# A change to a kernel

A Trainium2 kernel in Tile. Each change is traced through the code before it is run; then its result is given, and at the end why.

## The inputs

From the reference program:

~~~python
D_MODEL = 1024
BATCH = 1
SEQ = 1024
DEPTH = 1
D_MIX = 1024
POOL_WINDOWS = (2, 4, 8, 16)
POOL_WIDTH = 512
POOL_GROUP = POOL_WIDTH // len(POOL_WINDOWS)
N_HEADS = 8
N_KV_HEADS = 2
HEAD_DIM = 64
ATTN_WIDTH = N_HEADS * HEAD_DIM
KV_WIDTH = N_KV_HEADS * HEAD_DIM
N_IDX_HEADS = 8
IDX_DIM = 64
TOPK_MAX = 256
ROPE_THETA = 10000.0
Q_BLOCK = 128
EPS = 1e-6
SPLITS = (POOL_WIDTH, POOL_WIDTH, ATTN_WIDTH, KV_WIDTH, KV_WIDTH, ATTN_WIDTH,
          N_IDX_HEADS * IDX_DIM, IDX_DIM, N_IDX_HEADS)
D_IN_PROJ = 2888
kernel_name = "hybrid_pool_dsa_parallel_heads"
_drawn_inputs = setup_inputs
def setup_inputs(seed: int = 0) -> dict:
    key = jax.random.key(seed)
    ks = jax.random.split(key, 12)
    f32 = jnp.float32
    x = jax.random.normal(ks[0], (BATCH, SEQ, D_MODEL), f32)
    c = jax.random.normal(ks[1], (BATCH, D_MODEL), f32)
    norm_w = 1.0 + 0.1 * jax.random.normal(ks[2], (DEPTH, D_MODEL), f32)
    w_ada = jax.random.normal(ks[3], (DEPTH, D_MODEL, 3 * D_MODEL), f32) * D_MODEL ** -0.5
    b_ada = 0.01 * jax.random.normal(ks[4], (DEPTH, 3 * D_MODEL), f32)
    w_in = jax.random.normal(ks[5], (DEPTH, D_MODEL, D_IN_PROJ), f32) * D_MODEL ** -0.5
    q_norm_w = 1.0 + 0.1 * jax.random.normal(ks[6], (DEPTH, HEAD_DIM), f32)
    k_norm_w = 1.0 + 0.1 * jax.random.normal(ks[7], (DEPTH, HEAD_DIM), f32)
    w_pool = jax.random.normal(ks[8], (DEPTH, len(POOL_WINDOWS), POOL_GROUP, POOL_GROUP), f32) * POOL_GROUP ** -0.5
    pool_scale = 1.0 + 0.1 * jax.random.normal(ks[9], (DEPTH, POOL_WIDTH), f32)
    w_out = jax.random.normal(ks[10], (DEPTH, D_MIX, D_MODEL), f32) * D_MIX ** -0.5
    return {"x": x, "c": c, "norm_w": norm_w, "w_ada": w_ada, "b_ada": b_ada,
            "w_in": w_in, "q_norm_w": q_norm_w, "k_norm_w": k_norm_w,
            "w_pool": w_pool, "pool_scale": pool_scale, "w_out": w_out}
def setup_inputs(seed=0):
    import zlib
    import numpy as np
    out = dict(_drawn_inputs(seed))
    spreads = {}
    factors = {'b_ada': 5.547, 'q_norm_w': 8.0, 'k_norm_w': 8.0}
    for name, (base, spread) in spreads.items():
        noise = np.random.default_rng([zlib.crc32(name.encode()), seed]).standard_normal(out[name].shape)
        drawn = base * np.exp(spread * noise) if base else spread * noise
        out[name] = __import__('jax').numpy.asarray(drawn.astype(out[name].dtype))
    for name, factor in factors.items():
        out[name] = (out[name] * factor).astype(out[name].dtype)
    return out
~~~

## The kernel

This version passes the check below.

~~~python
from contextlib import ExitStack
import concourse.bass as bass
import concourse.tile as tile
from concourse import mybir
from concourse._compat import with_exitstack
F32 = mybir.dt.float32
F32R = mybir.dt.float32r
BF16 = mybir.dt.bfloat16
U16 = mybir.dt.uint16
I32 = mybir.dt.int32
AF = mybir.ActivationFunctionType
OP = mybir.AluOpType
AX = mybir.AxisListType
PSUM = bass.MemoryType.PSUM
P = 128
S = 1024
NT = 8
NH = 8
TOPK = 256
EPS = 1e-6
NEG = -3.0e38
MASK_NEG = -1.0e30
KVW = 328
NBIG = 35
WBUF = 4
KEYS = 33 * P
WORDER = [0, 9, 10, 11, 12, 13, 14, 15, 16, 1, 2, 3, 4, 5, 6, 7, 8]
SEL_RATE = 1.2
PV_LAG = 2
LEAD_S = 2
LEAD_E = 1
KEY_RATE = 0.6
FILL_RATE = 0.75
SWAP16 = [(i + 16) % 32 for i in range(32)]
@with_exitstack
def hybrid_layer(ctx, tc, xT, cT, nwT, badaT, wada, wq3, wet, wkv, qnw, knw, wpool,
                 pscale, wout, cosT, sinT, cosS, sinS, wcnt, ident_in, rowk, outT):
    nc = tc.nc
    V, A, G, PE = nc.vector, nc.scalar, nc.gpsimd, nc.tensor
    ctx.enter_context(tc.manual_schedule())
    cp = ctx.enter_context(tc.tile_pool(name="const", bufs=1))
    sp = ctx.enter_context(tc.tile_pool(name="small", bufs=2))
    rp = ctx.enter_context(tc.tile_pool(name="ring", bufs=2))
    bp = ctx.enter_context(tc.tile_pool(name="big", bufs=NBIG))
    dp = ctx.enter_context(tc.tile_pool(name="spill", bufs=1, space=bass.MemoryType.DRAM))
    p1 = ctx.enter_context(tc.tile_pool(name="ps1", bufs=4, space=PSUM))
    p2 = ctx.enter_context(tc.tile_pool(name="ps2", bufs=2, space=PSUM))
    cnt = [0]
    def nm(s):
        cnt[0] += 1
        return f"{s}_{cnt[0]}"
    def big(dt=F32, w=1024, s="b"):
        return bp.tile([P, w], dt, tag="b", name=nm(s))
    def ring(tag, shape, dt, bufs, pool=None):
        return (pool or rp).tile(shape, dt, tag=tag, name=nm(tag), bufs=bufs)
    def load(src, w=1024):
        t = ring("ld", [P, w], F32, 2)
        nc.sync.dma_start(t, src)
        return t
    def stage(w=512, parts=P):
        return ring("st", [parts, w], F32, 3)
    def small(s, w, dt=F32, bufs=2):
        return sp.tile([P, w], dt, tag=s, name=nm(s), bufs=bufs)
    def bank(w=512):
        return p1.tile([P, w], F32, tag="m", name=nm("m"))
    def pair():
        return p2.tile([P, 1024], F32, tag="s", name=nm("s"))
    def const(shape, dt, src=None, s="c"):
        t = cp.tile(shape, dt, name=nm(s))
        if src is not None:
            nc.sync.dma_start(t, src)
        return t
    def mm(out, lhsT, rhs, start, stop):
        PE.matmul(out, lhsT, rhs, start=start, stop=stop)
    def split_pool(src, hi, lo):
        G.tensor_scalar(hi, src, 1.0, 1.0, op0=OP.mult, op1=OP.mult)
        G.tensor_tensor(lo, src, hi.bitcast(F32), op=OP.subtract)
    def split_act(src, hi, lo):
        A.copy(hi, src)
        V.tensor_tensor(lo, src, hi.bitcast(F32), op=OP.subtract)
    class Streams:
        def __init__(self):
            self.items = []
        def add(self, gen, rate=1.0):
            self.items.append([gen, rate, 0.0])
        def tick(self):
            for it in list(self.items):
                it[2] += it[1]
                while it[2] >= 1.0:
                    it[2] -= 1.0
                    if next(it[0], self) is self:
                        self.items.remove(it)
                        break
        def drain(self):
            while self.items:
                for it in self.items:
                    it[2] = 1.0 - it[1]
                self.tick()
    side = Streams()
    def run(main):
        for _ in main:
            settle()
            side.tick()
    late = []
    def settle():
        while late:
            late.pop(0)()
    def seq(*gens):
        for g in gens:
            yield from g
    def once(fn, *args):
        fn(*args)
        yield
    c_sb = const([P, 8], F32, cT)
    xt = []
    for j in range(NT):
        t = big(s="xt")
        nc.sync.dma_start(t, xT[j])
        xt.append(t)
        if j == 0:
            ident = const([P, P], F32, ident_in)
    nw_sb = const([P, 8], F32, nwT)
    bada_sb = const([P, 24], F32, badaT)
    ones = const([P, 1], F32)
    G.memset(ones, 1.0)
    eps_sb = const([P, 1], F32)
    G.memset(eps_sb, EPS)
    blk = const([P, 2], F32)
    G.memset(blk, 0.0)
    G.memset(blk[0:64, 0:1], 1.0)
    G.memset(blk[64:128, 1:2], 1.0)
    masks = {}
    for i in range(2):
        n = (i + 1) * P
        m = cp.tile([P, n], BF16, name=nm("mask"))
        G.memset(m, 0.0)
        G.affine_select(m[:, i * P:n], m[:, i * P:n], pattern=[[-1, P]], base=0, channel_multiplier=1,
                        compare_op=OP.is_ge, fill=MASK_NEG)
        masks[i] = m
    keys = const([P, KEYS], U16)
    def key(i):
        o = sum((q + 1) * P for q in range(2, i))
        return keys[:, o:o + (i + 1) * P]
    mod_sb = const([P, 24], F32)
    gs = const([P, 8], F32)
    scb = big(s="scb")
    rsb = big(s="rsb")
    def modulation(w, col):
        m = mod_sb[:, col:col + 1]
        V.scalar_tensor_tensor(w, w, 1.0, scb, op0=OP.mult, op1=OP.mult, accum_out=m)
        V.tensor_tensor(m, m, bada_sb[:, col:col + 1], op=OP.add)
    hhi, hlo = [], []
    whl, ada, q3 = {}, {}, {}
    def lead_loads(j):
        ada[j] = []
        for q in range(2):
            t = big(s="wa")
            nc.sync.dma_start(t, wada[2 * j + q])
            ada[j].append(t)
        if j % 2 == 0:
            q3[j // 2] = load(wq3[j // 2], 768)
    def lead_split(j):
        w = q3[j // 2][:, j % 2 * 384:(j % 2 + 1) * 384]
        whl[j] = (ring("wh", [P, 384], F32R, WBUF), ring("wl", [P, 384], F32R, WBUF))
        split_pool(w, *whl[j])
    def lead_mod(j):
        modulation(ada[j][0], 8 + j)
        V.scalar_tensor_tensor(gs[:, j:j + 1], mod_sb[:, 8 + j:9 + j], 1.0, nw_sb[:, j:j + 1],
                               op0=OP.add, op1=OP.mult)
        modulation(ada[j][1], j)
    def lead_hi(j, ps=None):
        xn = big(s="xn")
        hhi.append(big(F32R, s="hhi"))
        for c in ([slice(0, 512), slice(512, 1024)] if j == 0 else [slice(0, 1024)]):
            if ps is not None:
                V.tensor_tensor(xn[:, c], xt[j][:, c], ps[:, c], op=OP.mult)
            else:
                G.tensor_tensor(xn[:, c], xt[j][:, c], rsb[:, c], op=OP.mult)
            A.activation(xn[:, c], xn[:, c], AF.Identity, scale=gs[:, j:j + 1], bias=mod_sb[:, j:j + 1])
            A.copy(hhi[j][:, c], xn[:, c])
        return xn
    def lead_lo(j, xn):
        hlo.append(big(F32R, s="hlo"))
        V.tensor_tensor(hlo[j], xn, hhi[j].bitcast(F32), op=OP.subtract)
    acc3 = [pair(), pair()]
    acc3c = [bank(), bank()]
    def qcol(e, half):
        if e < 2:
            return acc3[e][:, half * 512:(half + 1) * 512]
        return acc3c[half]
    sc = const([P, 8], F32)
    A.activation(sc, c_sb, AF.Silu)
    warm = const([P, 1], F32)
    A.activation(warm, eps_sb, AF.Sqrt)
    ps_c = [bank(), bank()]
    for b in range(NT):
        PE.transpose(ps_c[b // 4][:, b % 4 * P:(b % 4 + 1) * P], sc[:, b:b + 1].to_broadcast([P, P]), ident)
    for b in range(2):
        V.tensor_copy(scb[:, b * 512:(b + 1) * 512], ps_c[b])
    acc = None
    for j in range(NT):
        sq = big(s="sq")
        A.activation(sq, xt[j], AF.Square)
        if acc is not None:
            V.tensor_tensor(acc, acc, sq, op=OP.add)
        else:
            acc = sq
    for j in range(3):
        lead_loads(j)
    lead_split(0)
    ps_r = bank(8)
    for b in range(NT):
        mm(ps_r[:, b:b + 1], acc[:, b * P:(b + 1) * P], ones, True, True)
    rs = const([P, 8], F32)
    lead_mod(0)
    A.activation(rs, ps_r, AF.Sqrt, scale=1.0 / 1024.0, bias=eps_sb)
    V.reciprocal(rs, rs)
    ps_b = pair()
    for b in range(NT):
        PE.transpose(ps_b[:, b * P:(b + 1) * P], rs[:, b:b + 1].to_broadcast([P, P]), ident)
    xn = lead_hi(0, ps_b)
    A.copy(rsb, ps_b)
    lead_split(1)
    lead_mod(1)
    wk, wkq = [], []
    def load_wk(t):
        n = len(range(3 * t, min(3 * t + 3, NT))) * KVW
        wkq.append((load(wkv[:, 3 * t * KVW:3 * t * KVW + n], n), n))
    def split_wk(t):
        w, n = wkq[t]
        hi, lo = big(F32R, n, "wkh"), big(F32R, n, "wkl")
        split_act(w, hi, lo)
        for q in range(n // KVW):
            wk.append((hi[:, q * KVW:(q + 1) * KVW], lo[:, q * KVW:(q + 1) * KVW]))
    for j in range(NT):
        nxt = None
        lead_lo(j, xn)
        if j + 1 < NT:
            nxt = lead_hi(j + 1)
        if j + 2 < NT:
            lead_split(j + 2)
            lead_mod(j + 2)
        if j + 3 < NT:
            lead_loads(j + 3)
        if 4 <= j < 7:
            load_wk(j - 4)
        if j >= 5:
            split_wk(j - 5)
        whi, wlo = whl[j]
        steps = [(whi, hhi[j], k, h) for k in range(1) for h in range(2)]
        order = [(k, h) for k in range(3) for h in range(2)]
        if j == 0:
            order = [(0, 0), (1, 0), (0, 1), (1, 1), (2, 0), (2, 1)]
        for k, half in order:
            wt, ht = ((whi, hhi[j]), (wlo, hhi[j]), (whi, hlo[j]))[k]
            for e in range(3):
                mm(qcol(e, half), wt[:, e * P:(e + 1) * P], ht[:, half * 512:(half + 1) * 512],
                   j == 0 and k == 0, j == NT - 1 and k == 2)
        xn = nxt
    tabs = {}
    for n, src in (("cos", cosT), ("sin", sinT)):
        tabs[n] = big(s=n)
        nc.sync.dma_start(tabs[n], src)
    cosS_sb = const([P, 8, 64], F32, cosS)
    sinS_sb = const([P, 8, 64], F32, sinS)
    rowk_sb = const([P, 18], F32, rowk)
    qnw_sb = const([P, 1], F32, qnw)
    knw_sb = const([P, 64], F32, knw)
    psc_sb = const([P, 4], F32, pscale)
    wcnt_sb = const([P, 4, 16], F32, wcnt)
    wp_sb = const([P, 4, P], F32, wpool)
    wt_load, wt_split = {}, {}
    def need_load(n):
        if n < 17 and n not in wt_load:
            wt_load[n] = load(wet[WORDER[n]])
    def need_split(c):
        n, kh = c // 2, c % 2
        if n < 17 and c not in wt_split:
            need_load(n)
            wt_split[c] = (ring("wh", [P, 512], F32R, WBUF), ring("wl", [P, 512], F32R, WBUF))
            split_pool(wt_load[n][:, kh * 512:(kh + 1) * 512], *wt_split[c])
    def etile(n, out_cb):
        ps = [bank(), bank()]
        for kh in range(2):
            need_split(2 * n + kh)
            need_split(2 * n + kh + 1)
            need_load(n + 1)
            for half in range(2):
                if half == 1:
                    need_split(2 * n + kh + 2)
                for jj in range(4):
                    j = 4 * kh + jj
                    whi, wlo = wt_split[2 * n + kh]
                    for k, (wt, ht) in enumerate(((whi, hhi[j]), (wlo, hhi[j]), (whi, hlo[j]))):
                        mm(ps[half], wt[:, jj * P:(jj + 1) * P], ht[:, half * 512:(half + 1) * 512],
                           j == 0 and k == 0, j == NT - 1 and k == 2)
                if kh == 1:
                    late.append(lambda half=half: out_cb(half, ps[half]))
                yield
    def rotate(x, n0):
        xs = x[:, n0:]
        n = S - n0
        cos_sb, sin_sb = tabs["cos"][:, n0:], tabs["sin"][:, n0:]
        sw = big(w=n, s="sw")
        V.stream_shuffle(sw, xs, SWAP16)
        yield
        G.tensor_tensor(xs, xs, cos_sb, op=OP.mult)
        G.tensor_tensor(sw, sw, sin_sb, op=OP.mult)
        yield
        V.tensor_tensor(xs, xs, sw, op=OP.add)
    def stack(x, ta, tb):
        A.copy(ta[0:64], x[0:64])
        A.copy(tb[64:128], x[64:128])
        V.tensor_tensor(ta[64:128], x[0:64], ta[0:64].bitcast(F32), op=OP.subtract)
        V.tensor_tensor(tb[0:64], x[64:128], tb[64:128].bitcast(F32), op=OP.subtract)
    def rope_rows(src, out):
        t2 = stage().rearrange("p (s d) -> p s d", s=8)
        s5 = src.rearrange("p s (a h i) -> p s a h i", a=2, h=2)
        t5 = t2.rearrange("p s (a h i) -> p s a h i", a=2, h=2)
        c5 = sinS_sb.rearrange("p s (a h i) -> p s a h i", a=2, h=2)
        for h in range(2):
            for aa in range(2):
                V.tensor_tensor(t5[:, :, aa, h, :], s5[:, :, aa, 1 - h, :], c5[:, :, aa, h, :], op=OP.mult)
        V.tensor_tensor(src, src, cosS_sb, op=OP.mult)
        for d in range(2):
            V.tensor_tensor(out[:, :, d, :], src, t2, op=OP.add)
    def dup_transpose(rows, hi, lo):
        ps = pair()
        for st in range(NT):
            PE.transpose(ps[:, st * P:(st + 1) * P], rows[:, st, :], ident)
        yield
        split_act(ps, hi, lo)
    vrow = big(s="vrow")
    krow = big(s="krow")
    kirow = stage()
    wi = const([P, 8, 8], F32)
    def key_value_rows():
        for st in range(NT):
            ps = bank(KVW)
            for j in range(NT):
                hi, lo = wk[j]
                for k, (ht, wt) in enumerate(((hhi[j], hi), (hlo[j], hi), (hhi[j], lo))):
                    mm(ps, ht[:, st * P:(st + 1) * P], wt, j == 0 and k == 0, j == NT - 1 and k == 2)
            def cb(st=st, ps=ps):
                A.copy(krow[:, st * P:(st + 1) * P], ps[:, 0:128])
                A.copy(vrow[:, st * P:(st + 1) * P], ps[:, 128:256])
                A.copy(kirow[:, st * 64:(st + 1) * 64], ps[:, 256:320])
                A.mul(wi[:, st, :], ps[:, 320:328], 0.125 * 8 ** -0.5)
            late.append(cb)
            if st >= 5:
                need_load(0)
            if st == 6:
                need_split(0)
            yield
    qi = []
    def index_queries(x):
        yield from rotate(x, 256)
        yield
        ta, tb = big(F32R, S - 256, "qi"), big(F32R, S - 256, "qi")
        stack(x[:, 256:], ta, tb)
        qi.extend((ta, tb))
        yield
    qi_x = []
    for e in range(3):
        x = big(s="qix")
        if e < 2:
            A.copy(x, acc3[e])
        else:
            for half in range(2):
                A.copy(x[:, half * 512:(half + 1) * 512], qcol(e, half))
        qi_x.append(x)
    def gate_mods():
        for b in range(NT):
            modulation(load(wada[16 + b]), 16 + b)
            yield
    side.add(seq(*[index_queries(x) for x in qi_x]), 1.4)
    side.add(gate_mods(), 1.0)
    run(key_value_rows())
    settle()
    x3 = big(s="qix")
    ki_hi, ki_lo = big(F32R, s="kih"), big(F32R, s="kil")
    kid = ring("kt", [P, S], F32, 2).rearrange("p (s t d) -> p s t d", s=8, t=2)
    side.add(once(rope_rows, kirow.rearrange("p (s d) -> p s d", s=8), kid))
    run(etile(0, lambda half, ps: A.copy(x3[:, half * 512:(half + 1) * 512], ps)))
    side.drain()
    side.add(seq(dup_transpose(kid.rearrange("p s t d -> p s (t d)"), ki_hi, ki_lo), index_queries(x3)))
    ga_d = dp.tile([P, 4, S], F32, name="ga_d")
    mixp_d = dp.tile([P, 4, S], F32, name="mixp_d")
    def gates(e):
        def cb(half, ps):
            t = stage()
            A.activation(t, ps, AF.Silu)
            late.append(lambda: nc.sync.dma_start(ga_d[:, e, half * 512:(half + 1) * 512], t))
        return etile(1 + e, cb)
    run(gates(0))
    side.drain()
    score = {}
    s23 = big(w=896, s="score")
    score[2], score[3] = s23[:, 0:384], s23[:, 384:896]
    for i in range(4, NT):
        score[i] = big(w=(i + 1) * P, s="score")
    def index_scores():
        for i in (7, 6, 5, 4, 3, 2):
            n = (i + 1) * P
            for h in range(NH):
                ps = pair()
                qh = qi[h][:, i * P - 256:(i + 1) * P - 256]
                for c0 in range(0, n, 512):
                    c1 = min(n, c0 + 512)
                    mm(ps[:, c0:c1], qh, ki_hi[:, c0:c1], True, False)
                    mm(ps[:, c0:c1], qh, ki_lo[:, c0:c1], False, True)
                r = ring("kt", [P, S], F32, 2)
                A.activation(r[:, :n], ps[:, :n], AF.Relu)
                if h == 0:
                    V.tensor_scalar(score[i], r[:, :n], wi[:, i, 0:1], None, op0=OP.mult)
                else:
                    V.scalar_tensor_tensor(score[i], r[:, :n], wi[:, i, h:h + 1], score[i],
                                           op0=OP.mult, op1=OP.add)
                yield
            d = score[i][:, i * P:n]
            G.affine_select(d, d, pattern=[[-1, P]], base=0, channel_multiplier=1,
                            compare_op=OP.is_ge, fill=NEG)
    side.add(seq(gates(1), gates(2)), 1.0 / 6)
    run(index_scores())
    side.drain()
    tiles = list(range(2, NT))
    on_act = (6, 7)
    nt = len(tiles)
    def selection():
        W = [(i + 1) * P for i in tiles]
        c0, neg, sgn, kc = (small(s, nt, bufs=1) for s in ("c0", "neg", "sgn", "kc"))
        for q, i in enumerate(tiles):
            A.activation(ring("junk", [P, W[q]], BF16, 2), score[i], AF.Sign,
                         accum_out=c0[:, q:q + 1])
        yield
        V.tensor_tensor(neg, c0, rowk_sb[:, 0:nt], op=OP.is_lt)
        V.tensor_scalar(sgn, neg, -2.0, 1.0, op0=OP.mult, op1=OP.add)
        V.tensor_tensor(kc, neg, rowk_sb[:, nt:2 * nt], op=OP.mult)
        V.tensor_tensor(kc, kc, rowk_sb[:, 2 * nt:3 * nt], op=OP.add)
        def magnitude(q, i):
            m = ring("kt", [P, W[q]], F32, 2)
            A.activation(m, score[i], AF.Relu, scale=sgn[:, q:q + 1])
            return m.bitcast(U16)
        for q, i in enumerate(tiles):
            m = magnitude(q, i)
            V.tensor_copy(key(i), m[:, 1::2])
            yield
        def bisect(nbits, out):
            a0 = tiles.index(on_act[0])
            x = small("x", nt)
            V.memset(x[:, 0:a0], float(1 << (nbits - 1)))
            V.memset(x[:, a0:nt], float(1 << (nbits - 1)) - 0.5)
            for b in range(nbits - 1, -1, -1):
                c = small("c", nt)
                for q, i in enumerate(tiles):
                    if i in on_act:
                        A.activation(ring("ajunk", [P, W[q]], BF16, 1), key(i), AF.Sign,
                                     bias=x[:, q:q + 1], scale=-1.0, accum_out=c[:, q:q + 1])
                    else:
                        V.tensor_scalar(ring("junk", [P, W[q]], BF16, 2), key(i), x[:, q:q + 1], None,
                                        op0=OP.is_lt, op1=OP.add, accum_out=c[:, q:q + 1])
                yield
                a, y = small("a", nt), small("y", nt)
                if b:
                    V.tensor_scalar(y, x, -float(1 << (b - 1)), None, op0=OP.add)
                    x = small("x", nt)
                else:
                    V.tensor_scalar(y[:, 0:a0], x[:, 0:a0], -1.0, None, op0=OP.add)
                    V.tensor_scalar(y[:, a0:nt], x[:, a0:nt], -0.5, None, op0=OP.add)
                    x = out
                V.tensor_tensor(a, c, kc, op=OP.is_le)
                V.scalar_tensor_tensor(x, a, float(1 << b), y, op0=OP.mult, op1=OP.add)
        th, tl = small("th", nt, bufs=1), small("tl", nt, bufs=1)
        yield from bisect(15, th)
        for q, i in enumerate(tiles):
            m = magnitude(q, i)
            w, k2 = ring("selw", [P, W[q]], U16, 2), ring("selw", [P, W[q]], U16, 2)
            V.tensor_scalar(w, key(i), th[:, q:q + 1], 65535.0, op0=OP.is_gt, op1=OP.mult)
            V.scalar_tensor_tensor(k2, key(i), th[:, q:q + 1], m[:, 0::2], op0=OP.is_equal, op1=OP.mult)
            V.tensor_tensor(key(i), k2, w, op=OP.max)
            yield
        yield from bisect(16, tl)
        ti, tj = small("ti", nt, I32, 1), small("tj", nt, I32, 1)
        V.tensor_copy(ti, th)
        V.tensor_copy(tj, tl)
        V.tensor_scalar(ti, ti, 16, None, op0=OP.logical_shift_left)
        V.tensor_tensor(ti, ti, tj, op=OP.bitwise_or)
        nth = small("nth", nt, bufs=1)
        V.scalar_tensor_tensor(nth, ti.bitcast(F32), -1.0, sgn, op0=OP.mult, op1=OP.mult)
        sg = {}
        cg = small("cg", nt, bufs=1)
        def signs(q, i):
            sg[i] = ring("junk", [P, W[q]], BF16, 2)
            A.activation(sg[i], score[i], AF.Sign, bias=nth[:, q:q + 1], scale=1.0, accum_out=cg[:, q:q + 1])
        signs(0, tiles[0])
        for q, i in enumerate(tiles):
            if q + 1 < nt:
                signs(q + 1, tiles[q + 1])
            eq, cum = ring("selw", [P, W[q]], BF16, 2), ring("selw", [P, W[q]], U16, 2)
            V.tensor_scalar(eq, sg[i], 0.0, None, op0=OP.is_equal)
            V.tensor_tensor_scan(cum, eq, eq, 0.0, op0=OP.add, op1=OP.max)
            need = small("need", 1)
            V.tensor_scalar(need, cum[:, W[q] - 1:W[q]], cg[:, q:q + 1], 0.5, op0=OP.subtract, op1=OP.mult)
            V.tensor_scalar(need, need, float(TOPK - W[q] // 2), None, op0=OP.add)
            mk = key(i).bitcast(BF16)
            V.scalar_tensor_tensor(eq, cum, need, sg[i], op0=OP.is_le, op1=OP.add)
            V.tensor_scalar(mk, eq, 1.0, MASK_NEG, op0=OP.is_lt, op1=OP.mult)
            masks[i] = mk
            yield
    kT = []
    def attention_keys():
        ksq = big(s="ksq")
        kss = const([P, 16], F32)
        A.activation(ksq, krow, AF.Square)
        V.tensor_reduce(kss, ksq.rearrange("p (a d) -> p a d", d=64), axis=AX.X, op=OP.add)
        yield
        A.activation(kss, kss, AF.Sqrt, scale=1.0 / 64.0, bias=eps_sb)
        V.reciprocal(kss, kss)
        kn = krow.rearrange("p (a d) -> p a d", d=64)
        V.tensor_tensor(kn, kn, kss.unsqueeze(2).to_broadcast([P, 16, 64]), op=OP.mult)
        yield
        V.tensor_tensor(kn, kn, knw_sb.unsqueeze(1).to_broadcast([P, 16, 64]), op=OP.mult)
        yield
        k4 = krow.rearrange("p (s g d) -> p s g d", s=8, g=2)
        for g in range(2):
            kd = big(s="kd").rearrange("p (s t d) -> p s t d", s=8, t=2)
            rope_rows(k4[:, :, g, :], kd)
            yield
            yield
            kT.append((big(F32R, s="kh"), big(F32R, s="kl")))
            yield from dup_transpose(kd.rearrange("p s t d -> p s (t d)"), *kT[g])
            yield
    rsq = const([P, 8, 8], F32)
    q_d = dp.tile([P, 4, S], F32, name="q_d")
    def queries(e):
        sq, x = big(s="qsq"), big(s="qr")
        def after():
            pq = pair()
            for st in range(NT):
                mm(pq[:, st * 2:st * 2 + 2], sq[:, st * P:(st + 1) * P], blk, True, True)
            yield
            r = rsq[:, :, 2 * e:2 * e + 2]
            A.activation(r, pq[:, 0:16].rearrange("p (s h) -> p s h", h=2), AF.Sqrt, scale=1.0 / 64.0, bias=eps_sb)
            yield
            V.reciprocal(r, r)
            V.tensor_scalar(r, r, 0.125, None, op0=OP.mult)
            yield from rotate(x, 0)
            yield
            nc.sync.dma_start(q_d[:, e, :], x)
        def cb(half, ps):
            c = slice(half * 512, (half + 1) * 512)
            A.activation(sq[:, c], ps, AF.Square)
            A.activation(x[:, c], ps, AF.Copy, scale=qnw_sb)
            if half == 1:
                side.add(after(), 0.7)
        return etile(5 + e, cb)
    def pool_mixer(g):
        u, gp = big(s="u"), big(s="gp")
        def mix():
            cur = u
            win = 1
            for lv in range(g + 1):
                nx = big(s="nx")
                G.tensor_tensor(nx[:, win:], cur[:, win:], cur[:, 0:S - win], op=OP.add)
                G.tensor_copy(nx[:, 0:win], cur[:, 0:win])
                cur = nx
                win *= 2
                yield
            V.tensor_tensor(cur[:, 0:16], cur[:, 0:16], wcnt_sb[:, g, :], op=OP.mult)
            V.scalar_tensor_tensor(u, cur, 1.0 / win, u, op0=OP.mult, op1=OP.subtract)
            yield
            yield
            ps = pair()
            for half in range(2):
                c = slice(half * 512, (half + 1) * 512)
                mm(ps[:, c], wp_sb[:, g, :], u[:, c], True, True)
            yield
            for half in range(2):
                c = slice(half * 512, (half + 1) * 512)
                t = stage()
                V.scalar_tensor_tensor(t, ps[:, c], psc_sb[:, g:g + 1], gp[:, c], op0=OP.mult, op1=OP.mult)
                late.append(lambda c=c, t=t: nc.sync.dma_start(mixp_d[:, g, c], t))
            yield
        def cb_u(half, ps):
            A.copy(u[:, half * 512:(half + 1) * 512], ps)
        def cb_g(half, ps):
            A.activation(gp[:, half * 512:(half + 1) * 512], ps, AF.Silu)
            if half == 1:
                side.add(mix(), 1.0)
        yield from etile(9 + 2 * g, cb_u)
        yield from etile(10 + 2 * g, cb_g)
    vv = []
    def attention_values():
        for t in range(2):
            vv.append(big(F32R, s="vv"))
            v4 = vv[t].rearrange("p (a t d) -> p a t d", a=8, t=2)
            pv = vrow[:, t * 512:(t + 1) * 512].rearrange("p (a d) -> p a d", d=64)
            split_act(pv, v4[:, :, 0, :], v4[:, :, 1, :])
            yield
    side.add(selection(), SEL_RATE)
    side.add(attention_keys(), KEY_RATE)
    run(gates(3))
    for e in range(4):
        run(queries(e))
    side.add(attention_values(), 0.2)
    for g in range(4):
        run(pool_mixer(g))
    settle()
    mixa = {}
    qs, gates_in = {}, {}
    def queries_of(i):
        x = ring("kt", [P, 4, P], F32, 2)
        nc.sync.dma_start(x, q_d[:, :, i * P:(i + 1) * P])
        yield
        qq = big(F32R, s="qq").rearrange("p (e t s) -> p e t s", e=4, t=2)
        stack(x, qq[:, :, 0, :], qq[:, :, 1, :])
        qs[i] = qq
    def scores_of(i, g):
        n = (i + 1) * P
        qq = qs[i]
        mx, nb = small("mx", 4, bufs=4), small("nb", 4, bufs=4)
        per = min(4, 1024 // n)
        ex = []
        for q in range(4):
            ps = pair()
            qh = qq[:, 2 * g + q // 2, q % 2, :]
            for c0 in range(0, n, 512):
                c1 = min(n, c0 + 512)
                mm(ps[:, c0:c1], qh, kT[g][0][:, c0:c1], True, False)
                mm(ps[:, c0:c1], qh, kT[g][1][:, c0:c1], False, True)
            if q % per == 0:
                slot = big(w=per * n, s="ex")
            e = slot[:, (q % per) * n:(q % per + 1) * n]
            V.tensor_tensor_reduce(e, ps[:, :n], masks[i], scale=1.0, scalar=NEG,
                                   op0=OP.add, op1=OP.max, accum_out=mx[:, q:q + 1])
            ex.append(e)
            yield
        V.scalar_tensor_tensor(nb, mx, -1.0, rsq[:, i, 4 * g:4 * g + 4], op0=OP.mult, op1=OP.mult)
        qs[i, g] = (ex, nb)
    def softmax_of(i, g):
        ex, nb = qs[i, g]
        if g == 0:
            gates_in[i] = big(w=512, s="gt").rearrange("p (e s) -> p e s", e=4)
            nc.sync.dma_start(gates_in[i], ga_d[:, :, i * P:(i + 1) * P])
        sm, ri = small("sume", 4, bufs=4), small("ri", 4, bufs=4)
        for q in range(4):
            h = 4 * g + q
            A.activation(ex[q], ex[q], AF.Exp, bias=nb[:, q:q + 1], scale=rsq[:, i, h:h + 1],
                         accum_out=sm[:, q:q + 1])
            V.reciprocal(ri[:, q:q + 1], sm[:, q:q + 1])
            G.tensor_scalar(ex[q], ex[q], ri[:, q:q + 1], 1.0, op0=OP.mult, op1=OP.mult)
            yield
    def values_of(i, g):
        c = i // 4
        ex = qs[i, g][0]
        gt = gates_in[i]
        if (c, g) not in mixa:
            mixa[c, g] = (big(F32R, s="mah"), big(F32R, s="mal"))
        mh, ml = (t.rearrange("p (e s) -> p e s", e=2) for t in mixa[c, g])
        ot = bank()
        pws = []
        def pv(kb):
            vt = vv[kb // 4][:, (kb % 4) * 256 + g * P:(kb % 4) * 256 + (g + 1) * P]
            mm(ot, vt, pws[kb][:, 0, :], kb == 0, False)
            mm(ot, vt, pws[kb][:, 1, :], False, kb == i)
        for kb in range(i + 1):
            pt = bank()
            for q in range(4):
                PE.transpose(pt[:, q * P:(q + 1) * P], ex[q][:, kb * P:(kb + 1) * P], ident)
            pw = big(F32R, s="pw").rearrange("p (t n) -> p t n", t=2)
            pws.append(pw)
            split_act(pt, pw[:, 0, :], pw[:, 1, :])
            if kb >= PV_LAG:
                pv(kb - PV_LAG)
            yield
        for kb in range(max(0, i + 1 - PV_LAG), i + 1):
            pv(kb)
        yield
        ob = stage(parts=64)
        om = stage(256)
        A.copy(ob, ot[64:128, :])
        V.tensor_tensor(ob, ot[0:64, :], ob, op=OP.add)
        o4 = ob.rearrange("p (e t s) -> p e t s", e=2, t=2)
        om3 = om.rearrange("p (e s) -> p e s", e=2)
        for t in range(2):
            V.tensor_copy(om3[t * 64:(t + 1) * 64], o4[:, :, t, :])
        G.tensor_tensor(om3, om3, gt[:, 2 * g:2 * g + 2, :], op=OP.mult)
        yield
        s0 = (i % 4) * P
        V.tensor_copy(mh[:, :, s0:s0 + P], om3)
        V.tensor_tensor(ml[:, :, s0:s0 + P], om3, mh[:, :, s0:s0 + P].bitcast(F32), op=OP.subtract)
    wo = {}
    def wo_load(n):
        if n < 16 and n not in wo:
            wo[n] = load(wout[n % 8])
    wo_s = {}
    def wo_split(c):
        n, kh = c // 2, c % 2
        if n < 16 and c not in wo_s:
            wo_load(n)
            wo_s[c] = (ring("wh", [P, 512], F32R, WBUF), ring("wl", [P, 512], F32R, WBUF))
            split_pool(wo[n][:, kh * 512:(kh + 1) * 512], *wo_s[c])
    def project(c):
        cs = slice(c * 512, (c + 1) * 512)
        mph, mpl = [], []
        for g in range(4):
            hl = big(F32R, s="mp")
            t = stage()
            nc.sync.dma_start(t, mixp_d[:, g, cs])
            split_pool(t, hl[:, 0:512], hl[:, 512:1024])
            mph.append(hl[:, 0:512])
            mpl.append(hl[:, 512:1024])
            yield
        for g in range(2):
            for e in range(2):
                mph.append(mixa[c, g][0][:, e * 512:(e + 1) * 512])
                mpl.append(mixa[c, g][1][:, e * 512:(e + 1) * 512])
        for dt in range(NT):
            n = 8 * c + dt
            xo = stage()
            nc.sync.dma_start(xo, xT[dt, :, cs])
            ps = bank()
            for kh in range(2):
                wo_split(2 * n + kh)
                wo_load(n + 1)
                wo_split(2 * n + kh + 1)
                whi, wlo = wo_s[2 * n + kh]
                for kk in range(4):
                    k = 4 * kh + kk
                    for q, (wt, mt) in enumerate(((whi, mph), (wlo, mph), (whi, mpl))):
                        mm(ps, wt[:, kk * P:(kk + 1) * P], mt[k], k == 0 and q == 0, k == NT - 1 and q == 2)
                    if kk % 2:
                        yield
            V.scalar_tensor_tensor(xo, ps, mod_sb[:, 16 + dt:17 + dt], xo, op0=OP.mult, op1=OP.add)
            nc.sync.dma_start(outT[dt, :, cs], xo)
    def interleave(*gens):
        gens = [g for g in gens if g is not None]
        while gens:
            for g in list(gens):
                if next(g, gens) is gens:
                    gens.remove(g)
            yield
    units = [(i, g) for i in range(NT) for g in range(2)]
    nu = len(units)
    def stage_of(fn, u, first=False):
        if 0 <= u < nu and not (first and u % 2):
            return fn(units[u][0]) if first else fn(*units[u])
    for u in range(-LEAD_S - 1, nu):
        if u == 8:
            side.add(project(0), FILL_RATE)
        if u + LEAD_S >= 0 and u + LEAD_S < nu and units[u + LEAD_S][0] not in masks:
            side.drain()
        run(interleave(stage_of(values_of, u), stage_of(scores_of, u + LEAD_S), stage_of(softmax_of, u + LEAD_E),
                       stage_of(queries_of, u + LEAD_S + 1, True)))
    side.drain()
    run(project(1))
def _tables():
    import numpy as np
    half = 32
    e = -(np.arange(half, dtype=np.float32) / np.float32(half))
    freqs = (10000.0 ** e.astype(np.float64)).astype(np.float32)
    ang = np.arange(S, dtype=np.float32)[:, None] * freqs[None, :]
    cos = np.cos(ang.astype(np.float64)).astype(np.float32)
    sin = np.sin(ang.astype(np.float64)).astype(np.float32)
    ch = np.arange(64)
    f = (ch // 32) * 16 + ch % 16
    sign = np.where((ch % 32) < 16, -1.0, 1.0).astype(np.float32)
    cs = cos[:, f]
    sn = sin[:, f] * sign
    cosT = np.tile(cs.T, (2, 1))
    sinT = np.tile(sn.T, (2, 1))
    cosS = cs.reshape(8, P, 64).transpose(1, 0, 2)
    sinS = sn.reshape(8, P, 64).transpose(1, 0, 2)
    t = np.arange(16)
    wc = np.stack([w / np.minimum(t + 1, w) for w in (2, 4, 8, 16)]).astype(np.float32)
    wcnt = np.broadcast_to(wc[None], (P, 4, 16))
    w = np.arange(3, 9) * P
    f = np.where(w > 6 * P, 2, 1)
    rowk = np.concatenate([2 * TOPK - w, -f * (w - 255 - TOPK), w - f * TOPK])
    rowk = np.broadcast_to(rowk.astype(np.float32)[None], (P, 18))
    return dict(cosT=cosT, sinT=sinT, cosS=cosS, sinS=sinS, wcnt=wcnt,
                ident=np.eye(P, dtype=np.float32), rowk=rowk.astype(np.float32))
def _arrays(x, c, norm_w, w_ada, b_ada, w_in, q_norm_w, k_norm_w, w_pool, pool_scale, w_out):
    import numpy as np
    x, c, norm_w, w_ada, b_ada, w_in, q_norm_w, k_norm_w, w_pool, pool_scale, w_out = (
        np.asarray(a)[0] for a in (x, c, norm_w, w_ada, b_ada, w_in, q_norm_w, k_norm_w,
                                   w_pool, pool_scale, w_out))
    ch = np.arange(64)
    perm = (ch % 32 // 16) * 32 + (ch // 32) * 16 + ch % 16
    tb = _tables()
    a = {}
    a["xT"] = x.T.reshape(8, P, S)
    a["cT"] = c.reshape(8, P).T
    a["nwT"] = norm_w.reshape(8, P).T
    a["badaT"] = b_ada.reshape(24, P).T
    wt = w_ada.T.reshape(24, P, 1024)
    order = [b for j in range(8) for b in (8 + j, j)] + list(range(16, 24))
    a["wada"] = wt[order]
    sp = np.cumsum((512, 512, 512, 128, 128, 512, 512, 64, 8))
    u, gp, q, k, v, ga, qi, ki, wi = np.split(w_in, sp[:-1], axis=1)
    def heads(w):
        return w.reshape(1024, -1, 64)[:, :, perm].reshape(1024, -1)
    q, k, qi, ki = heads(q), heads(k), heads(qi), heads(ki)
    a["wq3"] = qi[:, :384].reshape(4, 2, P, 384).transpose(0, 2, 1, 3).reshape(4, P, 768)
    def et(w, e):
        return w[:, e * P:(e + 1) * P].reshape(8, P, P).transpose(1, 0, 2).reshape(P, 1024)
    tiles = [et(qi, 3)]
    for g in range(4):
        tiles += [et(u, g), et(gp, g)]
    tiles += [et(ga, e) for e in range(4)] + [et(q, e) for e in range(4)]
    a["wet"] = np.stack(tiles)
    kv = np.concatenate([k, v, ki, wi], axis=1)
    a["wkv"] = kv.reshape(8, P, KVW).transpose(1, 0, 2).reshape(P, 8 * KVW)
    a["qnw"] = np.tile(q_norm_w[perm], 2)[:, None]
    a["knw"] = np.broadcast_to(k_norm_w[perm][None], (P, 64))
    a["wpool"] = w_pool.transpose(1, 0, 2)
    a["pscale"] = pool_scale.reshape(4, P).T
    a["wout"] = np.stack([et(w_out, d) for d in range(8)])
    for n in ("cosT", "sinT", "cosS", "sinS", "wcnt", "ident", "rowk"):
        a[n] = tb[n]
    return {n: np.ascontiguousarray(t) for n, t in a.items()}
def kernel(**inputs):
    import numpy as np
    import concourse.bacc as bacc
    from concourse.bass_utils import run_bass_kernel_spmd
    arrays = _arrays(**inputs)
    nc = bacc.Bacc("TRN2", target_bir_lowering=False, num_devices=1)
    args = [nc.dram_tensor(n, t.shape, mybir.dt.from_np(t.dtype), kind="ExternalInput").ap()
            for n, t in arrays.items()]
    args.append(nc.dram_tensor("outT", (8, P, S), F32, kind="ExternalOutput").ap())
    with tile.TileContext(nc) as tc:
        hybrid_layer(tc, *args)
    r = run_bass_kernel_spmd(nc, [arrays], core_ids=[0])
    return np.ascontiguousarray(r.results[0]["outT"].reshape(1024, S).T).reshape(1, S, 1024)
~~~

## The check

Each version is built for the chip and then run in the instruction-level simulator with its race detector on. The run must end, and the outputs must be finite and agree with the reference within bounds. A version can fail by a data race, a semaphore race, a deadlock, NaN or inf, wrong values, a read of memory that it has not written, or a refusal by the build. The simulator fills memory that was never written with NaN and refuses most reads of bytes that still belong to an earlier tile. Tile gives a tile its slot at its first write; tiles of one tag take their slots in the order in which the code first writes them, while other ready work may be reordered; a deadlock over slots is found when the kernel is built. The race detector takes semaphore waits and drains, with what follows from them, as order. Queue order serves between TensorE's matmuls and transposes, except in the row-tile case below; on another engine it does not order a compute instruction's write after an earlier compute instruction's read, whatever the distance. It also counts as data races, when nothing orders them, two engines on one PSUM bank and 32-partition quadrant, reads included; two matmuls from different row tiles of one tiling mode into one bank and quadrant; and two Pool instructions in which different Q7 cores both read or both write the same 16 partitions, the cores being counted from each operand's start partition. A wait on an engine's compute instruction covers its earlier compute instructions. Most reads of SBUF or PSUM bytes last written under another tensor's name are refused, padding included.

## Change 1, to the kernel above

~~~diff
--- before.py
+++ after.py
@@ -25,12 +25,13 @@
 WBUF = 4
 KEYS = 33 * P
 WORDER = [0, 9, 10, 11, 12, 13, 14, 15, 16, 1, 2, 3, 4, 5, 6, 7, 8]
-SEL_RATE = 1.2
+SEL_RATE = 0.85
 PV_LAG = 2
 LEAD_S = 2
 LEAD_E = 1
 KEY_RATE = 0.6
-FILL_RATE = 0.75
+POOLED_RATE = 0.7
+ATTENDED_RATE = 0.25
 SWAP16 = [(i + 16) % 32 for i in range(32)]
 @with_exitstack
 def hybrid_layer(ctx, tc, xT, cT, nwT, badaT, wada, wq3, wet, wkv, qnw, knw, wpool,
@@ -279,7 +280,7 @@
             need_load(n)
             wt_split[c] = (ring("wh", [P, 512], F32R, WBUF), ring("wl", [P, 512], F32R, WBUF))
             split_pool(wt_load[n][:, kh * 512:(kh + 1) * 512], *wt_split[c])
-    def etile(n, out_cb):
+    def etile(n, out_cb, grain=4):
         ps = [bank(), bank()]
         for kh in range(2):
             need_split(2 * n + kh)
@@ -294,9 +295,10 @@
                     for k, (wt, ht) in enumerate(((whi, hhi[j]), (wlo, hhi[j]), (whi, hlo[j]))):
                         mm(ps[half], wt[:, jj * P:(jj + 1) * P], ht[:, half * 512:(half + 1) * 512],
                            j == 0 and k == 0, j == NT - 1 and k == 2)
-                if kh == 1:
-                    late.append(lambda half=half: out_cb(half, ps[half]))
-                yield
+                    if (jj + 1) % grain == 0:
+                        if kh == 1 and jj == 3:
+                            late.append(lambda half=half: out_cb(half, ps[half]))
+                        yield
     def rotate(x, n0):
         xs = x[:, n0:]
         n = S - n0
@@ -386,12 +388,12 @@
     side.add(seq(dup_transpose(kid.rearrange("p s t d -> p s (t d)"), ki_hi, ki_lo), index_queries(x3)))
     ga_d = dp.tile([P, 4, S], F32, name="ga_d")
     mixp_d = dp.tile([P, 4, S], F32, name="mixp_d")
-    def gates(e):
+    def gates(e, grain=4):
         def cb(half, ps):
             t = stage()
             A.activation(t, ps, AF.Silu)
             late.append(lambda: nc.sync.dma_start(ga_d[:, e, half * 512:(half + 1) * 512], t))
-        return etile(1 + e, cb)
+        return etile(1 + e, cb, grain)
     run(gates(0))
     side.drain()
     score = {}
@@ -420,7 +422,7 @@
             d = score[i][:, i * P:n]
             G.affine_select(d, d, pattern=[[-1, P]], base=0, channel_multiplier=1,
                             compare_op=OP.is_ge, fill=NEG)
-    side.add(seq(gates(1), gates(2)), 1.0 / 6)
+    side.add(seq(gates(1, 1), gates(2, 1)), 2.0 / 3)
     run(index_scores())
     side.drain()
     tiles = list(range(2, NT))
@@ -689,50 +691,63 @@
         s0 = (i % 4) * P
         V.tensor_copy(mh[:, :, s0:s0 + P], om3)
         V.tensor_tensor(ml[:, :, s0:s0 + P], om3, mh[:, :, s0:s0 + P].bitcast(F32), op=OP.subtract)
-    wo = {}
-    def wo_load(n):
-        if n < 16 and n not in wo:
-            wo[n] = load(wout[n % 8])
-    wo_s = {}
-    def wo_split(c):
-        n, kh = c // 2, c % 2
-        if n < 16 and c not in wo_s:
-            wo_load(n)
-            wo_s[c] = (ring("wh", [P, 512], F32R, WBUF), ring("wl", [P, 512], F32R, WBUF))
-            split_pool(wo[n][:, kh * 512:(kh + 1) * 512], *wo_s[c])
-    def project(c):
+    y_d = dp.tile([P, NT, S], F32, name="y_d")
+    mph, mpl = [], []
+    wchunks = [(0, dt) for dt in range(NT)] + [(1, dt) for _ in range(2) for dt in range(NT)]
+    wo, wo_s = {}, {}
+    def wo_load(q):
+        if q < len(wchunks) and q not in wo:
+            kh, dt = wchunks[q]
+            wo[q] = load(wout[dt][:, kh * 512:(kh + 1) * 512], 512)
+    def wo_split(q):
+        if q < len(wchunks) and q not in wo_s:
+            wo_load(q)
+            wo_s[q] = (ring("wh", [P, 512], F32R, WBUF), ring("wl", [P, 512], F32R, WBUF))
+            split_pool(wo[q], *wo_s[q])
+    def mixed_loads():
+        for g in range(4):
+            hi, lo, t = big(F32R, s="mph"), big(F32R, s="mpl"), load(mixp_d[:, g, :])
+            yield
+            split_pool(t, hi, lo)
+            mph.append(hi)
+            mpl.append(lo)
+            yield
+    def accumulate(ps, q, hi, lo, fine=2):
+        whi, wlo = wo_s[q]
+        for k in range(4):
+            for t, (wt, mt) in enumerate(((whi, hi), (wlo, hi), (whi, lo))):
+                mm(ps, wt[:, k * P:(k + 1) * P], mt[k], k == 0 and t == 0, k == 3 and t == 2)
+            if (k + 1) % fine == 0:
+                yield
+    def finish(ps, xo, dt, out):
+        V.scalar_tensor_tensor(xo, ps, mod_sb[:, 16 + dt:17 + dt], xo, op0=OP.mult, op1=OP.add)
+        nc.sync.dma_start(out, xo)
+    def project_pooled():
+        for dt in range(NT):
+            for q in range(dt, dt + 3):
+                wo_split(q)
+            wo_load(dt + 3)
+            for c in range(2):
+                cs = slice(c * 512, (c + 1) * 512)
+                xo = big(w=512, s="xo")
+                nc.sync.dma_start(xo, xT[dt, :, cs])
+                ps = bank()
+                yield from accumulate(ps, dt, [m[:, cs] for m in mph], [m[:, cs] for m in mpl])
+                late.append(lambda ps=ps, xo=xo, dt=dt, cs=cs: finish(ps, xo, dt, y_d[:, dt, cs]))
+    def project_attended(c):
         cs = slice(c * 512, (c + 1) * 512)
-        mph, mpl = [], []
-        for g in range(4):
-            hl = big(F32R, s="mp")
-            t = stage()
-            nc.sync.dma_start(t, mixp_d[:, g, cs])
-            split_pool(t, hl[:, 0:512], hl[:, 512:1024])
-            mph.append(hl[:, 0:512])
-            mpl.append(hl[:, 512:1024])
-            yield
-        for g in range(2):
-            for e in range(2):
-                mph.append(mixa[c, g][0][:, e * 512:(e + 1) * 512])
-                mpl.append(mixa[c, g][1][:, e * 512:(e + 1) * 512])
+        hi = [mixa[c, g][0][:, e * 512:(e + 1) * 512] for g in range(2) for e in range(2)]
+        lo = [mixa[c, g][1][:, e * 512:(e + 1) * 512] for g in range(2) for e in range(2)]
         for dt in range(NT):
-            n = 8 * c + dt
-            xo = stage()
-            nc.sync.dma_start(xo, xT[dt, :, cs])
+            q0 = 8 + 8 * c + dt
+            for q in range(q0, q0 + 3):
+                wo_split(q)
+            wo_load(q0 + 3)
+            xo = big(w=512, s="xo")
+            nc.sync.dma_start(xo, y_d[:, dt, cs])
             ps = bank()
-            for kh in range(2):
-                wo_split(2 * n + kh)
-                wo_load(n + 1)
-                wo_split(2 * n + kh + 1)
-                whi, wlo = wo_s[2 * n + kh]
-                for kk in range(4):
-                    k = 4 * kh + kk
-                    for q, (wt, mt) in enumerate(((whi, mph), (wlo, mph), (whi, mpl))):
-                        mm(ps, wt[:, kk * P:(kk + 1) * P], mt[k], k == 0 and q == 0, k == NT - 1 and q == 2)
-                    if kk % 2:
-                        yield
-            V.scalar_tensor_tensor(xo, ps, mod_sb[:, 16 + dt:17 + dt], xo, op0=OP.mult, op1=OP.add)
-            nc.sync.dma_start(outT[dt, :, cs], xo)
+            yield from accumulate(ps, q0, hi, lo)
+            late.append(lambda ps=ps, xo=xo, dt=dt, cs=cs: finish(ps, xo, dt, outT[dt, :, cs]))
     def interleave(*gens):
         gens = [g for g in gens if g is not None]
         while gens:
@@ -745,15 +760,18 @@
     def stage_of(fn, u, first=False):
         if 0 <= u < nu and not (first and u % 2):
             return fn(units[u][0]) if first else fn(*units[u])
+    side.add(seq(mixed_loads(), project_pooled()), POOLED_RATE)
     for u in range(-LEAD_S - 1, nu):
         if u == 8:
-            side.add(project(0), FILL_RATE)
+            side.drain()
+            side.add(project_attended(0), ATTENDED_RATE)
         if u + LEAD_S >= 0 and u + LEAD_S < nu and units[u + LEAD_S][0] not in masks:
             side.drain()
         run(interleave(stage_of(values_of, u), stage_of(scores_of, u + LEAD_S), stage_of(softmax_of, u + LEAD_E),
                        stage_of(queries_of, u + LEAD_S + 1, True)))
     side.drain()
-    run(project(1))
+    run(project_attended(1))
+    settle()
 def _tables():
     import numpy as np
     half = 32
~~~

### Trace

1. The hunks in order.
 - Constants: `SEL_RATE` 1.2 to 0.85; `FILL_RATE` replaced by `POOLED_RATE` 0.7 and `ATTENDED_RATE` 0.25.
 - `etile` gains `grain`; the yield and the `late.append` move inside the `jj` loop (tags `m`, `wh`, `wl`, `ld`).
 - `gates` passes `grain`; gates 1 and 2 run with grain 1 at rate 2/3.
 - `project` is split into `mixed_loads`, `project_pooled` and `project_attended`, with new DRAM `y_d`, eight `b` slots for `mph`/`mpl`, and `xo` moved from tag `st` to `b`.
 - The unit loop adds the pooled work first, drains at `u == 8`, adds attended(0), and ends with attended(1) and `settle()`.

2. `etile`. With grain 4 only `jj == 3` yields: 4 yields per tile, and `late` is appended just before the yield, as before. With grain 1 there are 16 yields, and the callback is appended only at `kh == 1 and jj == 3`, after that half's last matmul. Start and stop flags still depend on j and k. Closed.

3. Gates 1 and 2 beside `index_scores`. The main side yields 6·8 = 48 times, and 48·2/3 gives about 32 calls against 32 yields. The last callback may still sit in `late` when `side.drain()` makes call 33. Does anything need it sooner? gates(3) takes one bank, and its first yield reaches `settle()`, which runs the Silu and then the appended store. `ga_d` is read only in `softmax_of`, much later. At most two `m` banks are held. Closed.

4. `SEL_RATE`. Selection yields 1+6+15+6+16+6 = 50 times, so it needs 51 calls, or 60 ticks at 0.85. Ticks before the unit loop: 4 + 16 + 32 = 52, giving 44 calls, so no mask from 2 up exists yet.
 Rounds per `interleave` are the largest yield count plus one: u=-3 takes 2; u=-2 to 3 take 5 each; u=4,5 take 6; u=6,7 take 7. Before u=2, where `units[4][0]` is 2, 2+5·4 = 22 ticks have passed, 74 in all. Selection ended at tick 60. The drain guarded by `not in masks` never fires, so it cannot flush the pooled work early. Calls 45 to 51 use only `junk`, `selw` and `need`, not `kt`, so they do not meet the `kt` tiles of `queries_of`. Closed.

5. Is `mixp_d` written before `mixed_loads` reads it? mix(3) has 8 yields and is added at the last pool tick, where it makes call 1. Calls 2 to 8 fall on unit-loop ticks 1 to 7; call 8 appends both stores, and the settle of tick 8 issues them. `mixed_loads` reads g=3 at its call 7, near tick 10 at rate 0.7. Groups 0 to 2 ended before: mix(2) needs 8 calls and gets the last of them within pool_mixer(3). The load follows the store in trace order, and Tile adds the wait. The Trainium skill's DMA page says two DMAs on one queue are not ordered without a completion wait; here the tracked dependency supplies it.

6. Pooled projection count. `mixed_loads` has 8 yields, `project_pooled` 8·2·2 = 32: 40 yields, 41 calls. Ticks before u=8: 2+6·5+2·6+2·7 = 58, and 58·0.7 = 40.6, so 40 calls. The drain makes call 41, which only appends finish(dt=7, c=1).
 Does attended(0) read `y_d` before its write? The first round of u=8 calls `settle()` before `side.tick()`, and the first attended call comes at tick 4. All 16 writes of `y_d` precede it, so no unwritten DRAM is read. Had many items remained, `drain` would have left their finishes unsettled, but the count rules that out.

7. Attended count. Rounds for u=8 to 15 are 8, 8, 9, 9, 10, 10, 11, 11 = 76 ticks, 19 calls at 0.25. attended(0) has 16 yields and needs 17 calls (tick 68), so its last finish is settled inside the loop. `run(project_attended(1))` leaves finish(dt=7) in `late`, and the final `settle()` issues it. Every `outT[dt, :, cs]` is written. `mixa[0, g]` is complete after unit 7, `mixa[1, g]` after unit 15, both before their readers.

8. Weights and arithmetic. `wchunks` has 8 + 16 = 24 entries. Indices 0–7 are (0,dt), 8–15 are (1,dt) for c=0, 16–23 are (1,dt) for c=1, and `q0 = 8 + 8*c + dt` agrees. Half 0 of `wout[dt]` met k 0–3 (pooled) in the old code, half 1 met `mixa` in (g,e) order; the new lists keep that. The result is (x + gate·pooled) + gate·attended, the same sum. Each bank starts at `k == 0 and t == 0`, one group per bank, which satisfies the PSUM page's rule on `first_mm`. `mph` holds all four entries from call 8, before `project_pooled` starts at call 9.

9. Rings. `wh`/`wl`: dt, dt+1, dt+2 are live, 3 of 4. `ld`: one prefetched chunk plus one being split, 2 of 2; at the hand-over `wo_load(10)` waits for `wo_split(10)`, which takes it first. PSUM `m`: `ot`, `pt`, the old `ps` awaiting finish and the new `ps` make 4 of 4, each released without another bank.

10. Tag `b`, 35 slots. The fullest place looks like u=7, where the eight pooled tiles still live. Held throughout: `vv` 2, `kT` 4, `mph`/`mpl` 8, `mixa` 4, gates 2 = 20.
 - Round 2: `ex` 2+4+2 = 8, `qq` 2, `pw` 2, `xo` 2 (items 13 and 14, since call 37 falls on tick 53): 34.
 - Round 3: the third `pw` makes 35; `pv(0)` frees one, then the next `ex` makes 35 again; settle frees an `xo`.
 - Round 4: `ex` 9, `qq` 2, `pw` 3, `xo` 1: 35. The last transposes then free two `ex`.
 Never 36. After u=8 the eight are gone. At u=11, round 4: 2+4+`qq` 2+`ex` 12+2+`mixa` 8+`pw` 2+`xo` 2 = 34 before the old `qq` leaves; round 5 trades `qq` for `pw` at 34.
 Earlier, pool_mixer(3) now keeps 5 scores: 16 `hhi`/`hlo` + 5 + 4 + 2 + 2 + 4 = 33 at most. Even a momentary excess would block only a write whose release (`pv`, `finish`) does not depend on it.

11. Legality. `split_pool` on GpSimd reads and writes SBUF only. `finish` has one PSUM input, on VectorE. `xo` of width 512 is fully written by its DMA before it is read. mix(3)'s `s` pair beside one pair of `scores_of` makes 2 of 2. No new SBUF tag is added.

12. Weighing. Nothing found fails. The riskiest new access is the read `nc.sync.dma_start(xo, y_d[:, dt, cs])` against the deferred `finish`; the 40 of 41 calls and the `settle()` in `run` close it. Next is the `b` tag at exactly 35. The forecast is a pass, with the remaining doubt in the slot margin.

Verdict before the run: it passes the check (chance of passing: 85 in 100).

### Result

The version passed the check.

## Why change 1 passed

A near version deadlocked:

~~~text
DeadlockException: Deadlock detected!
Tile st_909_3573 (needed by I-3576, InstTensorCopy from kernel.py::688) is waiting for a slot of tag 'st' of pool 'ring' (bufs=3); all of that tag's slots are held by st_886_3498, st_906_3563, st_908_3572.
If the tiles on a line above must be live at the same time, raise bufs= for their tag or give some of them another tag.
  line 849, in kernel: with tile.TileContext(nc) as tc:
~~~

From that version to this one:

~~~diff
--- before.py
+++ after.py
@@ -730,5 +730,5 @@
             for c in range(2):
                 cs = slice(c * 512, (c + 1) * 512)
-                xo = stage()
+                xo = big(w=512, s="xo")
                 nc.sync.dma_start(xo, xT[dt, :, cs])
                 ps = bank()
@@ -744,5 +744,5 @@
                 wo_split(q)
             wo_load(q0 + 3)
-            xo = stage()
+            xo = big(w=512, s="xo")
             nc.sync.dma_start(xo, y_d[:, dt, cs])
             ps = bank()
~~~

The easiest place to break was the slot count around `xo`. `project_pooled` and `project_attended` no longer finish a tile inline: they append `finish` to `late`, and their next step writes a new `xo` before yielding. Two `xo` tiles are then live until `settle()`, which `run` calls only after the main generators' next round. When that round is the last but one part of `values_of`, it writes `ob` and `om`.

In the near version `xo` came from `stage()`, tag `st`, three slots. Two `xo` plus `ob` and `om` need four. The message fits: `st_909_3573`, wanted by an `InstTensorCopy`, is `om`; `st_908_3572` is likely `ob`, and `st_886_3498` and `st_906_3563` likely the two `xo`. The `finish` that frees the older one comes later in the code, on VectorE too, behind the blocked copy. The rule is the check's and the message's: tiles of one tag live together must fit its slots.

`xo = big(w=512, s="xo")` leaves `st` with two tiles there. Tag `b` has 35 slots and holds at most 35: at u=7, and also in `index_scores`, which this change did not enlarge (16 `hhi`/`hlo`, 8 `qi`, 5 scores, `krow`, `vrow`, 2 tables, `ki_hi` and `ki_lo`). The earlier kernel's `project` issued its final `V.scalar_tensor_tensor` inline, so one `xo` plus `ob` and `om` made three. `y_d` is safe: 40 of 41 pooled calls precede the drain at u=8.

On a chip. No chip run of this version is shown, and a pass in the simulator leaves that open.

The trace in hindsight. The forecast was right. Step 10's count of tag `b` at u=7 decided it, with step 6 for `y_d`; no step counted `st`, where the near version failed.

Step 10, false: an excess "would block only a write whose release (`pv`, `finish`) does not depend on it". The near run deadlocked with a deferred `finish` pending. Also "Round 4: `ex` 9 ... `pw` 3": the last transposes precede that `pw`, so `ex` is 7 and the total 33. At u=11 "round 5 trades `qq` for `pw` at 34" is false as well: attended call 7 falls on tick 28, round 3, so the settle of round 4 has already freed the older `xo`, and round 5 holds 33.

Step 4, false: calls 45 to 51 "use only `junk`, `selw` and `need`". Call 45 also writes `a`, `y`, `ti`, `tj`, `nth` and `cg`; none is `kt`.

The pass settles the doubt over the `b` margin.

To carry over. When a consumer is moved into a deferred callback, recount every tag its operand uses: the old tile stays live beside the new one until the callback is issued, together with what the main stream takes in between. Under `tc.manual_schedule()`, as here, a release that comes later on the blocked engine's own queue does not help.
